# A change to a kernel

A Trainium2 kernel in raw Bass. Each change is traced through the code before it is run; then its result is given, and at the end why.

## The inputs

From the reference program:

~~~python
D_MODEL = 1024
BATCH = 1
SEQ = 1024
DEPTH = 1
DEC_BATCH = 1
DEC_SEQ = 32
PAST_LEN = 256
CHUNK = 64
N_META = 16
HEAD_DIM = 64
A_HEADS = 8
A_KV_HEADS = 2
A_GROUP = A_HEADS // A_KV_HEADS
A_WINDOW = 128
A_WIN_CHUNKS = A_WINDOW // CHUNK
B_HEADS = 8
SB_BLOCK = 128
ROPE_THETA = 10000.0
N_GROUPS = 4
EXPERTS_PER_GROUP = 8
N_EXPERTS = N_GROUPS * EXPERTS_PER_GROUP
TOP_K = 2
D_EXPERT = 512
MOE_BLOCK = 128
LN_EPS = 1e-5
NEG_INF = -1e30
ALPHA = (2 * DEPTH) ** 0.25
BETA_INIT = (8 * DEPTH) ** -0.25
A_Q = A_HEADS * HEAD_DIM
A_KV = A_KV_HEADS * HEAD_DIM
B_W = B_HEADS * HEAD_DIM
OFF_QA = 0
OFF_KA = OFF_QA + A_Q
OFF_VA = OFF_KA + A_KV
OFF_QB = OFF_VA + A_KV
OFF_KB = OFF_QB + B_W
OFF_VB = OFF_KB + B_W
OFF_GA = OFF_VB + B_W
OFF_GB = OFF_GA + D_MODEL
IN_W = OFF_GB + D_MODEL
kernel_name = 'hybrid_swa_sink_stickbreak_hmoe_stream'
~~~

The reference program's inputs, by name, type and shape:

~~~text
x_prompt: float32 [1, 1024, 1024]
x_sample: float32 [1, 32, 1024]
cache_a_k: float32 [1, 1, 128, 2, 64]
cache_a_v: float32 [1, 1, 128, 2, 64]
cache_b_k: float32 [1, 1, 256, 8, 64]
cache_b_v: float32 [1, 1, 256, 8, 64]
meta_tokens: float32 [16, 1024]
w_in: float32 [1, 1024, 4352]
attn_sinks: float32 [1, 8]
w_oa: float32 [1, 512, 1024]
w_ob: float32 [1, 512, 1024]
w_out: float32 [1, 1024, 1024]
ln1_g: float32 [1, 1024]
ln1_b: float32 [1, 1024]
w_router_group: float32 [1, 1024, 4]
b_router_group: float32 [1, 4]
w_router_expert: float32 [1, 1024, 32]
b_router_expert: float32 [1, 32]
w_gate: float32 [1, 32, 1024, 512]
w_up: float32 [1, 32, 1024, 512]
w_down: float32 [1, 32, 512, 1024]
ln2_g: float32 [1, 1024]
ln2_b: float32 [1, 1024]
~~~

## The kernel

This version passes the check below. Parts that the changes do not touch are left out, as marked.

~~~python
from contextlib import ExitStack
import concourse.bass as bass
from concourse import mybir
ALU = mybir.AluOpType
ACT = mybir.ActivationFunctionType
AX = mybir.AxisListType
F32 = mybir.dt.float32
F32R = mybir.dt.float32r
I32 = mybir.dt.int32
U32 = mybir.dt.uint32
P = 128
D = 1024
SEQ, DEC, META, PAST = 1024, 32, 16, 256
TOK = SEQ + DEC + META
LIVE = SEQ + DEC
SAM, MET = SEQ, SEQ + DEC
KD = D // P
HD = 64
NH = 8
PAIRS = NH // 2
NT = SEQ // P
AWIN = 128
NE, NG, EPG = 32, 4, 8
DE = 512
MAXBLK = NE + 2 * LIVE // P
# ... lines 26 to 30 left out
C_QA, C_KA, C_VA, C_QB, C_KB, C_VB = 0, 4, 5, 6, 10, 14
NCH = 18
# ... lines 33 to 45 left out
Z_A, TURN_A, OUT_A, FILL = 3, 1, 0, 5
# ... lines 47 to 52 left out
UNITS = [(p, i, lo, hi) for p in range(PAIRS) for i in range(NT) for lo, hi in PIECES[i]]
NUNIT = len(UNITS)
UPP = NUNIT // PAIRS
BW = META + 3 * P
SKEYS = META + PAST + DEC
MROW = 32
MCOLS = HD + META
def width(n):
    return SKEYS if n == NUNIT else P * (UNITS[n][3] - UNITS[n][2]) + (META if UNITS[n][2] == 0 else 0)
def opens(n):
    return n == NUNIT or UNITS[n][3] == UNITS[n][1] + 1
def closes(n):
# ... lines 65 to 75 stand in the diff
NGATE = 2 * KD
NTHIRD = 3 * NGATE
LATE = 3
# ... lines 79 to 89 stand in the diff
NR = NG + NE
GC = KD * DE
SILU_SET = "silu_and_others"
NCOL = NE * NTL
BATCH = [(0, 4), (4, 6), (6, NTL)]
TB = 4
RING = 4
PLACES = 64
# ... lines 98 to 112 left out
def build(nc, io):
    with ExitStack() as ctx:
# ... lines 115 to 120 left out
        class Region:
            def __init__(self, base):
                self.at = base
            def take(self, name, shape, dt=F32):
                n = 4
                for k in shape[1:]:
                    n *= k
                t = nc.alloc_sbuf_tensor_at(name, shape, dt, offset=self.at)
                self.at += (n + 31) // 32 * 32
                assert self.at <= limit, (name, self.at, limit)
                return t
            def split(self, name, shape):
                hi = self.take(name + "_hi", shape, F32R)
                raw = nc.alloc_sbuf_tensor_at(name + "_raw", shape, F32, offset=self.at)
                return raw, hi, self.take(name + "_lo", shape, F32R)
        ps = ctx.enter_context(nc.psum_tensor("ps", [P, 8, 512], F32))
        keep = Region((nc.sbuf_base + 31) // 32 * 32)
        const = keep.take("const", [P, K_N])
        ident, ntri, nones, sup, ones, _, rot = (const[:, k:k + P] for k in range(0, 7 * P, P))
# ... lines 140 to 149 left out
        U = r.take("U", [P, NCH, TOK])
# ... lines 151 to 178 left out
        assert a_keys.at <= work - (NCH - C_QB) * TOK * 4
# ... lines 180 to 182 left out
        vn = r.take("vn", [P, NT, P])
        vall_m = r.take("vall_m", [META, PAIRS, P])
        vall_s = r.take("vall_s", [DEC, PAIRS, P])
# ... lines 186 to 194 stand in the diff
        def u_at(c):
            return nc_u + c * TOK * 4
        nc_u = work - NCH * TOK * 4
        cv_b = nc.alloc_sbuf_tensor_at("cv_b", [P, 2, PAIRS * P], F32, offset=u_at(C_KB))
        ck_b = nc.alloc_sbuf_tensor_at("ck_b", [P, PAIRS, PAST], F32, offset=u_at(C_VB))
        oa_lo = nc.alloc_sbuf_tensor_at("oa_lo", [P, 4, TOK], F32R, offset=u_at(C_QA))
        ob_lo = nc.alloc_sbuf_tensor_at("ob_lo", [P, 4, TOK], F32R, offset=u_at(C_QB))
# ... lines 202 to 215 left out
        assert r.at <= nc_u
# ... lines 217 to 219 left out
        seen = [r.take(f"seen{n}", [P, NE]) for n in range(len(BATCH) + 1)]
        assert r.at <= nc_u
        r = Region(nc_u)
# ... lines 223 to 229 stand in the diff
        xn = [r.take(f"xn{n}", [P, D]) for n in range(2)]
        hT = r.take("hT", [P, KD, P])
# ... lines 232 to 239 stand in the diff
        ms_hi[0], ms_lo[0] = (r.take(f"ms_{n}0", [P, KD, P], F32R) for n in ("hi", "lo"))
        g2 = r.take("g2", [P, D])
        b2 = r.take("b2", [P, D])
        wr = r.take("wr", [P, KD, NR])
# ... lines 244 to 246 left out
        gcol = r.take("gcol", [P, KD])
        bcol = r.take("bcol", [P, KD])
# ... lines 249 to 274 left out
        last_blk = r.take("last_blk", [1, NE], I32)
# ... lines 276 to 311 left out
        def s(name):
            if name not in sems:
                sems[name] = sem(name)
            return sems[name]
# ... lines 316 to 323 left out
        def _(sp):
# ... lines 325 to 337 left out
            for k in range(2, NCH):
                sp.wait_ge(s("u_mm"), 3 * (k - 1))
                sp.dma_start(wraw[k % 2][:], io["w_u"][CHUNKS[k]]).then_inc(s(f"w_in{k % 2}"), 16)
                if k == FIRST + 1:
                    sp.wait_ge(s("u_out"), 3)
                    sp.dma_start(io["vat"], U[:, C_VA, SEQ - AWIN:MET]).then_inc(s("a_stored"), 16)
                    sp.wait_ge(s("rope_done"), 3)
                    sp.dma_start(io["kat"], U[:, C_KA, SEQ - AWIN:MET]).then_inc(s("a_stored"), 16)
# ... lines 346 to 351 left out
            sp.dma_start(io["kvb"], U[:, C_KB:NCH, 0:MET]).then_inc(s("b_stored"), 16)
# ... lines 353 to 356 left out
            sp.wait_ge(s("b_turn"), TURN_OF_V[0] + 1)
# ... lines 358 to 374 left out
            sp.wait_ge(s("b_out"), NT * PAIRS)
# ... lines 376 to 450 left out
        def _(pe):
# ... lines 452 to 493 left out
            pe.transpose(ps[0:META, OUT_A, P:2 * P], U[:, C_VA, MET:TOK], ident).then_inc(s("va_tr"), 1)
# ... lines 495 to 500 left out
            def a_scores(n):
                i, m = divmod(n, PAIRS)
                W, w = a_width(n), max(i - 1, 0)
# ... lines 504 to 509 left out
                for q, k in ((qah, kah), (qal, kah), (qah, kal)):
                    for g in range(2):
                        rows = slice(HD * g, HD * g + HD)
# ... lines 513 to 515 left out
            def as_scores():
# ... lines 517 to 520 left out
                for g in range(2):
                    rows = slice(HD * g, HD * g + HD)
# ... lines 523 to 528 left out
            def a_turn(n):
# ... lines 530 to 539 left out
                pe.transpose(a_block(2 * nb)[0:MCOLS, :], prob_m[n % 2][:], ident).then_inc(s("a_turn"), 1)
# ... lines 541 to 550 left out
            def a_values(n):
# ... lines 552 to 555 left out
                for t in range(nb):
                    for g in range(2):
                        rows, x = slice(HD * g, HD * g + HD), pts[:, P * (2 * t + g):P * (2 * t + g) + P]
                        pe.matmul(ps[rows, OUT_A, 0:P], van[:, i - nb + 1 + t, rows], x, start=t == 0, stop=False,
                                  skip_group_check=True)
                for g in range(2):
                    rows = slice(HD * g, HD * g + HD)
# ... lines 563 to 566 left out
            def as_values():
# ... lines 568 to 570 left out
                for k, v in enumerate((cv_a, van_m, van_s)):
                    for g in range(2):
                        rows = slice(HD * g, HD * g + HD)
# ... lines 574 to 596 left out
            def b_block(k):
                return ps[:, 4 + k // 4, P * (k % 4):P * (k % 4) + P]
            def b_scores(n):
                p, i, lo, hi = UNITS[n]
                W, k0 = width(n), META + P * lo if lo else 0
                if n >= 2:
                    pe.wait_ge(s("b_keep"), n - 1)
                if n % UPP == 0:
                    pe.wait_ge(s("b_lokq"), 3 * p + 5 if p else 3)
                if n == EARLY // P:
                    pe.wait_ge(s("b_lokq"), 5)
                for q, k in ((qh, kh), (ql, kh), (qh, kl)):
                    for a in range(2):
                        rows = slice(HD * a, HD * a + HD)
                        last = pe.matmul(ps[:, 2 * (n % 2) + a, 0:W], q[rows, P * i:P * i + P], k[rows, k0:k0 + W],
                                         start=q is qh and k is kh, stop=k is kl, skip_group_check=True)
                last.then_inc(s("b_z"), 1)
            def b_turn_values(p):
                pe.wait_ge(s("b_turned"), TURN_OF_V[p])
                for t in range(NT):
                    last = pe.transpose(b_block(t), U[:, C_VB + p, P * t:P * t + P], ident)
                last.then_inc(s("b_turn"), 1)
            def b_turn(n):
                p, i, lo, hi = UNITS[n]
                off = 0 if lo else META
                pe.wait_ge(s("b_w"), n + 1)
# ... lines 623 to 653 stand in the diff
                n = NUNIT
                pe.wait_ge(s("b_keep"), n - 1)
                pe.wait_ge(s("cache_in"), 16 * 4)
                pe.wait_ge(s("s_q"), 1)
                for a in range(2):
                    rows = slice(HD * a, HD * a + HD)
                    for m in range(PAIRS):
                        o = ps[DEC * m:DEC * m + DEC, 2 * (n % 2) + a, :]
                        q = qs[rows, m, :]
                        pe.matmul(o[:, 0:META], q, U[rows, C_KB + m, MET:TOK], start=True, stop=True,
                                  tile_position=(HD * a, DEC * m), skip_group_check=True)
                        pe.matmul(o[:, META:META + PAST], q, ck_b[rows, m, :], start=False, stop=True,
                                  tile_position=(HD * a, DEC * m), skip_group_check=True)
                        pe.matmul(o[:, META + PAST:SKEYS], q, U[rows, C_KB + m, SAM:MET], start=False, stop=False,
                                  tile_position=(HD * a, DEC * m), skip_group_check=True)
                    last = pe.matmul(ps[:, 2 * (n % 2) + a, META + PAST:SKEYS], smask[:, 0:P], ident[0:DEC, 0:DEC],
                                     start=False, stop=True, skip_group_check=True)
                last.then_inc(s("b_z"), 1)
            def s_turn():
                n = NUNIT
# ... lines 674 to 680 stand in the diff
                    last = pe.transpose(b_block(4 * a + 3)[0:DEC, :], w[:, META + PAST:SKEYS], ident)
                last.then_inc(s("b_turn"), 1)
# ... lines 683 to 689 stand in the diff
                        h = 2 * m + a
                        o = ps[rows, OUT_B, DEC * m:DEC * m + DEC]
# ... lines 692 to 698 stand in the diff
                f, part = divmod(g, QUARTERS)
                c, j = divmod(f, 3)
                cols = slice(TW * j, TW * j + TW)
                o = ps[:, gate_bank(f), 0:TW]
                if part == 0:
                    if j == 0:
                        pe.wait_ge(s("gate_split"), c + 1)
                    if f == 0:
                        pe.wait_ge(s("b_vsmall_out"), 2 + 2 * PAIRS)
                    elif gate_bank(f) == GATE_B:
                        pe.wait_ge(s("gate_sig"), f)
                for k in range(KD // QUARTERS * part, KD // QUARTERS * (part + 1)):
                    pe.matmul(o, ghi[c % 2][:, k, :], xh[:, k, cols], start=k == 0, stop=False, skip_group_check=True)
                    pe.matmul(o, ghi[c % 2][:, k, :], xl[:, k, cols], start=False, stop=False, skip_group_check=True)
                    last = pe.matmul(o, glo[c % 2][:, k, :], xh[:, k, cols], start=False, stop=k == KD - 1,
                                     skip_group_check=True)
                if part == QUARTERS - 1:
                    last.then_inc(s("gate_mm"), 1)
# ... lines 717 to 739 stand in the diff
                gate_quarter(g)
            def mix_third(i, j):
                q, cols = 3 * i + j, slice(TW * j, TW * j + TW)
# ... lines 743 to 745 left out
                for w, (hi, lo) in enumerate(((oa_hi, oa_lo), (ob_hi, ob_lo))):
# ... lines 747 to 766 left out
            def turn_gains():
                pe.wait_ge(s("ln1_in"), 16 * 2)
                for n, g in enumerate((g1, b1)):
                    for k in range(KD):
                        last = pe.transpose(ps[:, 6 + n, k:k + 1], g[0:1, P * k:P * k + P], ident[0:1, 0:1])
# ... lines 772 to 778 stand in the diff
            def route_logits(t):
                M = rows_of(t)
                pe.wait_ge(s("hT_out"), 2 * t + 2)
# ... lines 782 to 935 left out
        def _(act):
            act.preload_act_table_set("natural_log_exp_and_others")
            for k in range(KD):
                act.wait_ge(s(f"k_in{k}"), 16)
                act.activation(xh[:, k, :], xraw[:, k, :], ACT.Copy).then_inc(s("x_hi"), 1)
                if k < 2:
                    act.wait_ge(s(f"w_in{k}"), 16)
                    act.activation(whi[k][:], wraw[k][:], ACT.Copy).then_inc(s("w_hi"), 1)
            def evacuate(k, j):
                a, b = TCUT[j], TCUT[j + 1]
                act.wait_ge(s("u_mm"), 3 * k + j + 1)
                act.activation(U[:, CHUNKS[k], a:b], ps[:, fill_bank(k, j), 0:b - a], ACT.Copy).then_inc(s("u_out"), 1)
# ... lines 948 to 959 left out
            for j in range(2):
                act.activation(van[:, 4 * j:4 * j + 4, :], ps[:, TURN_A + j, :].rearrange("p (t c) -> p t c", t=4),
                               ACT.Copy).then_inc(s("va_out"), 1)
            act.activation(van_s[:], ps[0:DEC, OUT_A, 0:P], ACT.Copy).then_inc(s("va_out"), 1)
            act.activation(van_m[:], ps[0:META, OUT_A, P:2 * P], ACT.Copy).then_inc(s("va_out"), 1)
            act.wait_ge(s("blank"), 1)
            act.activation(van_z[0:META, 0:HD], ps[0:META, OUT_A, P:P + HD], ACT.Copy).then_inc(s("va_out"), 1)
            act.activation(van_z[MROW:MROW + META, HD:P], ps[MROW:MROW + META, OUT_A, HD:P], ACT.Copy
                           ).then_inc(s("va_out"), 1)
            def a_stage_q(i):
                if i >= 2:
                    act.wait_ge(s("a_z"), PAIRS * (i - 1))
                act.activation(qah[i % 2][:], U[:, C_QA:C_QA + 4, P * i:P * i + P], ACT.Copy).then_inc(s("a_qhi"), 1)
# ... lines 973 to 980 left out
            def a_drain(n):
# ... lines 982 to 985 left out
                act.activation(pts[:, 0:P * k], ps[:, TURN_A:TURN_A + 2, :].rearrange("p b c -> p (b c)")[:, 0:P * k],
                               ACT.Copy).then_inc(s("a_turned"), 1)
# ... lines 988 to 1004 left out
            def stage_kq(p, c0=0, c1=SEQ):
                if c0 == 0:
                    act.activation(kh[:, 0:META], U[:, C_KB + p, MET:TOK], ACT.Copy).then_inc(s("b_hikq"), 1)
                act.activation(kh[:, META + c0:META + c1], U[:, C_KB + p, c0:c1], ACT.Copy).then_inc(s("b_hikq"), 1)
                act.activation(qh[:, c0:c1], U[:, C_QB + p, c0:c1], ACT.Copy, scale=SCALE).then_inc(s("b_hikq"), 1)
            def weigh(n):
# ... lines 1011 to 1017 stand in the diff
            def drain_turn(n):
# ... lines 1019 to 1027 stand in the diff
                    act.wait_ge(s("b_pv"), UPP * p)
                act.activation(vn[:].rearrange("p t c -> p (t c)"), turned(NT), ACT.Copy
                               ).then_inc(s("b_turned"), 1)
            def gate_sigmoid(f):
                act.wait_ge(s("gate_mm"), f + 1)
                if f >= 2:
                    act.wait_ge(s(f"gate_put{f % 2}"), 16 * (f // 2))
                act.activation(sgt[f % 2][:], ps[:, gate_bank(f), 0:TW], ACT.Sigmoid).then_inc(s("gate_sig"), 1)
            def gate_round(c):
                act.wait_ge(s(f"gate_in{c % 2}"), 16 * (c // 2) + 16)
                act.activation(ghi[c % 2][:], graw[c % 2][:], ACT.Copy).then_inc(s("gate_hi"), 1)
# ... lines 1039 to 1045 left out
            drain_values(0)
            weigh(0)
            act.wait_ge(s("blank"), 5 + PAIRS)
            for p in range(PAIRS):
                for a in range(2):
                    rows, cols = slice(MROW * a, MROW * a + META), slice(HD * a, HD * a + HD)
# ... lines 1052 to 1075 stand in the diff
            for a in range(2):
                rows = slice(HD * a, HD * a + HD)
                act.activation(U[rows, C_QB:C_QB + PAIRS, SAM:MET],
                               ps[rows, OUT_B, 0:PAIRS * DEC].rearrange("p (m q) -> p m q", m=PAIRS), ACT.Copy
                               ).then_inc(s("s_out"), 1)
            act.wait_ge(s("s_out"), 2)
            def mix_round(i):
                act.wait_ge(s(f"mix_in{i % 2}"), 16 * (i // 2) + 16)
                act.activation(mhi[i % 2][:], mraw[i % 2][:], ACT.Copy).then_inc(s("mix_hi"), 1)
            act.activation(oa_hi[:, :, 0:LIVE], U[:, C_QA:C_QA + 4, 0:LIVE], ACT.Copy).then_inc(s("oa_hi"), 1)
            mix_round(0)
            act.activation(ob_hi[:, :, 0:LIVE], U[:, C_QB:C_QB + 4, 0:LIVE], ACT.Copy).then_inc(s("oa_hi"), 1)
# ... lines 1088 to 1090 left out
            for i in range(KD):
# ... lines 1092 to 1094 left out
                act.activation(ohi[:, i, :], oraw[:, i, :], ACT.Copy).then_inc(s("o_hi"), 1)
            def ms_round(t):
# ... lines 1097 to 1099 left out
                act.activation(ms_hi[n][:, :, 0:M], mT[:, :, P * t:P * t + M], ACT.Copy).then_inc(s("ms_hi"), 1)
# ... lines 1101 to 1130 left out
            def drain_y(done):
                act.wait_ge(s("w_used2"), 2 * done)
                act.wait_ge(s("give_step"), 2 * done - 1)
                for c in range(2):
                    act.activation(yb[:, 512 * c:512 * c + 512], ps[:, 5 + c, :], ACT.Copy).then_inc(s("y_read"), 1)
            def round_third(n, e, pieces=range(4)):
                for q in pieces:
# ... lines 1138 to 1140 left out
                    act.activation(e_hi[n][:, c], e_raw[n][:, c], ACT.Copy).then_inc(s("d_hi" if n == 2 else "e_hi"), 1)
# ... lines 1142 to 1145 left out
            def round_x(b):
                act.wait_ge(s("xb_tr"), b + 1)
                for c in range(2):
                    act.activation(xb_hi[:, 4 * c:4 * c + 4, :], ps[:, 2 + c, :].rearrange("p (k m) -> p k m", k=4),
                                   ACT.Copy).then_inc(s("xb_hi"), 1)
            def round_h(half, b):
                act.wait_ge(s("hb_tr"), 2 * b + (half + 1))
# ... lines 1153 to 1161 stand in the diff
                if not first:
                    round_third(2, e, range(2))
# ... lines 1164 to 1174 stand in the diff
                        silu(0, more)
                        round_h(0, more)
                        silu(1, more)
                        round_x(more + 1)
                        round_h(1, more)
            round_third(2, 0)
            hT_drain(NTL - 1)
            round_third(0, 0)
            round_third(1, 0, range(2))
            route_exp(2)
# ... lines 1185 to 1197 stand in the diff
                M, v, f = rows_of(ORDER[j]), mv[j % 2], yg[j % YB]
                act.wait_ge(s("y_sum"), j + 1)
                act.activation(v[0:M, 1:2], v[0:M, 0:1], ACT.Copy, scale=-1.0 / D).then_inc(s("y_mean"), 1)
# ... lines 1201 to 1209 left out
        def _(dve):
# ... lines 1211 to 1263 left out
            def a_soft(n):
                W, st, e, z = a_width(n), stat[n % 2], prob[n % 2], ps[:, Z_A:Z_A + 2, 0:a_width(n)]
# ... lines 1266 to 1270 left out
                if n == NUA:
                    dve.tensor_copy(e[:, :, 0:W], z).then_inc(s("a_mask"), 1)
                else:
                    dve.tensor_tensor(e[:, :, 0:W], z, amask[:, BAND - W:BAND].rearrange("p (o k) -> p o k", o=1
                                      ).to_broadcast([P, 2, W]), ALU.add).then_inc(s("a_mask"), 1)
                dve.wait_ge(s("a_mask"), n + 1)
                dve.tensor_reduce(st[:, 0, :], e[:, :, 0:W], AX.X, ALU.max).then_inc(s("a_max"), 1)
# ... lines 1278 to 1282 left out
            def a_norm(n):
                st, W = stat[n % 2], a_width(n)
# ... lines 1285 to 1297 left out
            def a_take(n):
# ... lines 1299 to 1302 left out
                else:
                    i, m = divmod(n, PAIRS)
                    dve.tensor_copy(U[:, C_QA + m, P * i:P * i + P], ps[:, OUT_A, 0:P]).then_inc(s("a_out"), 1)
# ... lines 1306 to 1316 left out
            def stage_rest(p, c0=0, c1=SEQ):
                done = 3 * p + 3 if p else 1
                if c0:
                    done = 3
                else:
                    dve.wait_ge(s("b_hikq"), done)
                    dve.tensor_tensor(kl[:, 0:META], U[:, C_KB + p, MET:TOK], as_f32(kh[:, 0:META]), ALU.subtract
                                      ).then_inc(s("b_lokq"), 1)
                k = slice(META + c0, META + c1)
                dve.wait_ge(s("b_hikq"), done + 1)
                dve.tensor_tensor(kl[:, k], U[:, C_KB + p, c0:c1], as_f32(kh[:, k]), ALU.subtract
                                  ).then_inc(s("b_lokq"), 1)
                dve.wait_ge(s("b_hikq"), done + 2)
                dve.scalar_tensor_tensor(out=ql[:, c0:c1], in0=U[:, C_QB + p, c0:c1], scalar=SCALE,
                                         in1=as_f32(qh[:, c0:c1]), op0=ALU.mult, op1=ALU.subtract
                                         ).then_inc(s("b_lokq"), 1)
            def sticks(n):
                W, x = width(n), left[n % 2]
# ... lines 1335 to 1339 left out
                if not opens(n):
                    dve.wait_ge(s("b_scan"), 2 * n)
                    first = BW - width(n - 1)
                    dve.tensor_copy(x[:, :, BW:BW + 1], left[(n - 1) % 2][:, :, first:first + 1]
                                    ).then_inc(s("b_carry"), 1)
                elif refills(n):
                    dve.memset(x[:, :, BW:BW + 1], 1.0).then_inc(s("b_carry"), 1)
                for a in range(2):
                    k = keep_b[n % 2][:, a, 0:W][:, ::-1]
                    start = 1.0 if opens(n) else left[(n - 1) % 2][:, a, first:first + 1]
                    floor, over = (later[:, BW - W:BW][:, ::-1], ALU.max) if opens(n) and n < NUNIT else (k, ALU.bypass)
                    dve.tensor_tensor_scan(x[:, a, BW - W:BW][:, ::-1], k, floor, start, ALU.mult, over
# ... lines 1352 to 1372 stand in the diff
            dve.memset(left[1][:, :, BW:BW + 1], 1.0).then_inc(s("b_carry"), 1)
            def gate_rest(c):
                dve.wait_ge(s("gate_hi"), c + 1)
                dve.tensor_tensor(glo[c % 2][:], graw[c % 2][:], as_f32(ghi[c % 2][:]), ALU.subtract
# ... lines 1377 to 1392 stand in the diff
                dve.tensor_tensor(mlo[i % 2][:], mraw[i % 2][:], as_f32(mhi[i % 2][:]), ALU.subtract
                                  ).then_inc(s("mix_split"), 1)
            for n, (hi, lo, c) in enumerate(((oa_hi, oa_lo, C_QA), (ob_hi, ob_lo, C_QB))):
                dve.wait_ge(s("oa_hi"), n + 1)
                dve.tensor_tensor(lo[:, :, 0:LIVE], U[:, c:c + 4, 0:LIVE], as_f32(hi[:, :, 0:LIVE]), ALU.subtract
# ... lines 1398 to 1400 left out
            def mix_of(i, j):
# ... lines 1402 to 1404 left out
                if q == 0:
                    dve.wait_ge(s("gate_mm"), NTHIRD)
# ... lines 1407 to 1463 left out
            def gain_routes():
                dve.wait_ge(s("wr_in"), 16 * 2)
                dve.wait_ge(s("gain_tr"), 1)
# ... lines 1467 to 1473 stand in the diff
            def take_sums():
                dve.wait_ge(s("wr_sum"), 1)
# ... lines 1476 to 1545 left out
            def place(b):
                t0, t1 = BATCH[b]
                T, t = t1 - t0, slice(t0, t1)
                at = ps[:, 6, PLACES:PLACES + NE * T].rearrange("p (t o e) -> p t o e", t=T, o=1)
# ... lines 1550 to 1561 left out
            def mark(n0, n1):
                for n in range(n0, n1):
                    t, k, M = n // 2, n % 2, rows_of(n // 2)
                    if n >= RING:
                        dve.wait_ge(s("r_filled"), n - RING + 1)
# ... lines 1567 to 1582 left out
            def rest_third(n, e, pieces=range(4)):
                for q in pieces:
                    if n == 2:
                        dve.wait_ge(s("d_hi"), 4 * e + (q + 1))
                    else:
                        dve.wait_ge(s("e_hi"), 8 * e + (4 * n + q + 1))
                    c = slice(PIECE * q, PIECE * q + PIECE)
                    dve.tensor_tensor(e_lo[n][:, c], e_raw[n][:, c], as_f32(e_hi[n][:, c]), ALU.subtract
                                      ).then_inc(s("d_split" if n == 2 else "e_split"), 1)
# ... lines 1592 to 1622 left out
            dve.wait_ge(s("h_done"), NT)
# ... lines 1624 to 1634 left out
            dve.tensor_scalar(tokens[:], rank_i[:], 1, None, ALU.arith_shift_right).then_inc(s("tokens"), 1)
# ... lines 1636 to 1641 left out
            dve.tensor_scalar(last_blk[:], total[0:1, :], -1.0, None, ALU.add).then_inc(s("plan"), 1)
# ... lines 1643 to 1653 left out
            dve.tensor_copy(blk_i[:, 0, :], ps[0:1, 1, 0:MAXBLK + 2]).then_inc(s("plan"), 1)
# ... lines 1655 to 1670 left out
            def rest_h(half, b):
                dve.wait_ge(s("hb_hi"), 2 * b + (half + 1))
                dve.tensor_tensor(hb_lo[:, 2 * half:2 * half + 2, :],
# ... lines 1674 to 1692 stand in the diff
                        rest_h(0, more)
                        hidden(1, more, False)
                        rest_x(more + 1)
                        rest_h(1, more)
            rest_x(0)
            rest_third(1, 0)
# ... lines 1699 to 1703 left out
            rest_third(2, 0, range(3, 4))
            hidden(1, 0, True)
            rest_x(1)
            rest_h(1, 0)
# ... lines 1708 to 1718 stand in the diff
                M = rows_of(t)
                last = dve.tensor_scalar(share[0:M, t, 0:M], ident[0:M, 0:M], prow[0:M, t, 1:2], None, ALU.mult)
# ... lines 1721 to 1737 left out
            def settle_rows(j):
# ... lines 1739 to 1741 left out
                dve.wait_ge(s("gained"), NT + j + 1)
# ... lines 1743 to 1755 left out
        def _(pool):
# ... lines 1757 to 1760 left out
            pool.tensor_copy(qas_s[:], U[:, C_QA:C_QA + 4, SAM:MET]).then_inc(s("as_staged"), 1)
# ... lines 1762 to 1768 left out
            pool.memset(later[:, 0:BW - P], 0.0).then_inc(s("b_later"), 1)
            pool.tensor_tensor(later[:, BW - P:BW], sup, ident, ALU.add).then_inc(s("b_later"), 1)
# ... lines 1771 to 1798 left out
            def fetch(b, first):
                if not first:
# ... lines 1801 to 1804 left out
                    pool.tensor_copy(idx[:, 0:1], tokens[:, bass.ds(column, 1)]).then_inc(s("idx_set"), 1)
# ... lines 1806 to 1813 left out
            def give(done):
                column = pool.value_load(blk_i[0:1, 1, bass.ds(done - 1, 1)], min_val=0, max_val=NE * NTL - 1)
                pool.tensor_copy(idx[:, 1:2], dest[:, bass.ds(column, 1)]).then_inc(s("idx_out"), 1)
# ... lines 1817 to 1825 left out
            pool.wait_ge(s("tokens"), 1)
# ... lines 1827 to 1921 left out
~~~

## The check

Each version is built for the chip and then run in the instruction-level simulator with its race detector on. The run must end, and the outputs must be finite and agree with the reference within bounds. A version can fail by a data race, a semaphore race, a deadlock, NaN or inf, wrong values, a read of memory that it has not written, or a refusal by the build. The simulator fills memory that was never written with NaN and refuses most reads of bytes that still belong to an earlier tile.

## Change 1, to the kernel above

~~~diff
--- before.py
+++ after.py
@@ -65,11 +65,11 @@
     return n == NUNIT or UNITS[n][2] == 0
 def refills(n):
     return not opens(n) or (n >= 2 and not opens(n - 2))
-TURNS = [("v", 0)]
+TURNS = []
 for _n in range(NUNIT):
+    if _n % UPP == 0:
+        TURNS.append(("v", _n // UPP))
     TURNS.append(("w", _n))
-    if _n and _n % UPP == 0:
-        TURNS.append(("v", _n // UPP))
 TURNS.append(("w", NUNIT))
 TURN_OF_W = {n: k for k, (what, n) in enumerate(TURNS) if what == "w"}
 TURN_OF_V = {p: k for k, (what, p) in enumerate(TURNS) if what == "v"}
@@ -79,11 +79,34 @@
 OUT_B, GATE_B = 6, 7
 QUARTERS = 4
 EARLY = 2 * P
-CYCLE = 4
-PIECES_BY = {0: ((), (0, 1, 2)), 1: ((3,), (4, 5)), 2: ((6, 7), (8,)), 3: ((9,), (10, 11))}
-assert NUNIT // CYCLE * 3 == NTHIRD - LATE and NUNIT % CYCLE == 0
-def gate_pieces(n, late):
-    return [3 * QUARTERS * (n // CYCLE) + k for k in PIECES_BY[n % CYCLE][late]]
+GROUPS = []
+for _n in range(NUNIT + 1):
+    if _n < NUNIT and (_n % UPP == 0 or len(GROUPS[-1]) == 2):
+        GROUPS.append([])
+    GROUPS[-1].append(_n)
+NGROUP = len(GROUPS)
+SLOTS_OF = [[2] * (len(_group) + 1) for _group in GROUPS]
+SLOTS_OF[(UPP - 1) // 2][0] = 0
+SLOTS_OF[-1] = [0, 2, 0]
+assert sum(map(sum, SLOTS_OF)) == QUARTERS * (NTHIRD - LATE)
+def gate_pieces(g, k):
+    first = sum(map(sum, SLOTS_OF[:g])) + sum(SLOTS_OF[g][:k])
+    return range(first, first + SLOTS_OF[g][k])
+def gates_ending(g, k):
+    return [q // QUARTERS for q in gate_pieces(g, k) if q % QUARTERS == QUARTERS - 1]
+def units_after(g):
+    return GROUPS[g + 1] if g + 1 < NGROUP else []
+def starts_pair(g):
+    return g > 0 and GROUPS[g][0] % UPP == 0
+def stages_pair(g):
+    return units_after(g)[-1:] != [NUNIT] and [n % UPP for n in units_after(g)[-1:]] == [UPP - 1]
+ROUND_AT, _due = {}, []
+for _g in range(NGROUP):
+    for _k in range(len(GROUPS[_g]) + 1):
+        _due += [f // 3 + 1 for f in gates_ending(_g, _k) if f % 3 == 0 and f // 3 + 1 < NGATE]
+        if _due and _k < max(1, len(units_after(_g))):
+            ROUND_AT[_g, _k] = _due.pop(0)
+assert not _due and len(ROUND_AT) == NGATE - 1
 def gate_bank(f):
     return GATE_B if f < NTHIRD - 2 else 4 + f - (NTHIRD - 2)
 NTL = NT + 1
@@ -186,9 +209,8 @@
         vz = [const[:, K_NTRI:K_NTRI + P], const[:, K_NONES:K_NONES + P], r.take("vz2", [P, P]), r.take("vz3", [P, P])]
         wgt_m = [const[:, K_MASK + BW:K_MASK + BW + MCOLS], r.take("wgt_m1", [P, MCOLS])]
         keep_b = [r.take(f"keep{n}", [P, 2, BW]) for n in range(2)]
-        wgt = [r.take(f"wgt{n}", [P, 2, BW]) for n in range(2)]
         left = [r.take(f"left{n}", [P, 2, BW + 1]) for n in range(2)]
-        wt = r.take("wt", [P, 8 * P])
+        wt = [r.take(f"wt{n}", [P, 8 * P]) for n in range(2)]
         qs = r.take("qs", [P, PAIRS, DEC])
         graw, ghi, glo = zip(*[r.split(f"wgate{n}", [P, KD, P]) for n in range(2)])
         sgt = [r.take(f"sgt{n}", [P, TW]) for n in range(2)]
@@ -223,7 +245,7 @@
         hkeep = r.take("hkeep", [P, NTL, D])
         moe_small = r.at
         b1 = r.take("b1", [P, D])
-        at_slot = [r.take(f"at_slot{n}", [P, P]) for n in range(RING)]
+        at_slot = [r.take(f"at_slot{n}", [P, P], F32R) for n in range(RING)]
         posx = r.take("posx", [P, TB, 2, NE])
         assert r.at <= moe_small + 2 * 4096
         ms_hi, ms_lo = ([None, r.take(f"ms_{n}1", [P, KD, P], F32R)] for n in ("hi", "lo"))
@@ -232,8 +254,9 @@
         g1 = r.take("g1", [P, D])
         assert r.at <= work
         tokens = r.take("tokens", [P, NCOL], I32)
+        wr_b = tokens[:].bitcast(F32).rearrange("p (k c) -> p k c", k=KD)
         ring_at = r.at
-        at_col = [r.take(f"at_col{n}", [P, NCOL]) for n in range(RING)]
+        at_col = [r.take(f"at_col{n}", [P, NCOL], F32R) for n in range(RING)]
         count = r.take("count", [P, NCOL])
         assert r.at <= work
         r = Region(after_m)
@@ -623,31 +646,31 @@
                 pe.wait_ge(s("b_turned"), TURN_OF_W[n])
                 for t in range(hi - lo):
                     for a in range(2):
-                        last = pe.transpose(b_block(2 * t + a), wgt[n % 2][:, a, off + P * t:off + P * t + P], ident)
+                        last = pe.transpose(b_block(2 * t + a), keep_b[n % 2][:, a, off + P * t:off + P * t + P],
+                                            ident)
                 if lo == 0:
                     last = pe.transpose(b_block(2 * hi)[0:MCOLS, :], wgt_m[n % 2][:, :], ident)
                 last.then_inc(s("b_turn"), 1)
             def b_values(n):
                 p, i, lo, hi = UNITS[n]
                 tile = NT * p + i
+                out = slice(P * (tile % 2), P * (tile % 2) + P)
                 pe.wait_ge(s("b_turned"), TURN_OF_W[n] + 1)
-                if n % UPP == 0:
-                    pe.wait_ge(s("b_turned"), TURN_OF_V[p] + 1)
                 if n == 0:
                     pe.wait_ge(s("b_vsmall_out"), 2 + 2 * PAIRS)
-                if opens(n) and tile:
-                    pe.wait_ge(s("b_out"), tile)
+                if opens(n) and tile >= 2:
+                    pe.wait_ge(s("b_out"), tile - 1)
                 for t in range(hi - lo):
                     for a in range(2):
                         rows = slice(HD * a, HD * a + HD)
-                        x = wt[:, P * (2 * t + a):P * (2 * t + a) + P]
-                        last = pe.matmul(ps[rows, OUT_B, 0:P], vn[:, lo + t, rows], x, start=opens(n) and t == 0,
+                        x = wt[n % 2][:, P * (2 * t + a):P * (2 * t + a) + P]
+                        last = pe.matmul(ps[rows, OUT_B, out], vn[:, lo + t, rows], x, start=opens(n) and t == 0,
                                          stop=False, skip_group_check=True)
                 if lo == 0:
                     for a in range(2):
                         rows = slice(HD * a, HD * a + HD)
-                        last = pe.matmul(ps[rows, OUT_B, 0:P], vz[p][0:MCOLS, rows],
-                                         wt[0:MCOLS, P * 2 * hi:P * 2 * hi + P], start=False, stop=True,
+                        last = pe.matmul(ps[rows, OUT_B, out], vz[p][0:MCOLS, rows],
+                                         wt[n % 2][0:MCOLS, P * 2 * hi:P * 2 * hi + P], start=False, stop=True,
                                          skip_group_check=True)
                 last.then_inc(s("b_pv"), 1)
             def s_scores():
@@ -674,7 +697,7 @@
                 pe.wait_ge(s("b_w"), n + 1)
                 pe.wait_ge(s("b_turned"), TURN_OF_W[n])
                 for a in range(2):
-                    w = wgt[n % 2][:, a, :]
+                    w = keep_b[n % 2][:, a, :]
                     pe.transpose(b_block(4 * a), w[:, META:META + P], ident)
                     pe.transpose(b_block(4 * a + 1), w[:, META + P:META + PAST], ident)
                     pe.transpose(b_block(4 * a + 2)[0:META, :], w[:, 0:META], ident)
@@ -683,7 +706,7 @@
             def s_values():
                 n = NUNIT
                 pe.wait_ge(s("b_turned"), TURN_OF_W[n] + 1)
-                pe.wait_ge(s("b_out"), NT * PAIRS)
+                pe.wait_ge(s("b_out"), NT * PAIRS - 1)
                 for a in range(2):
                     rows = slice(HD * a, HD * a + HD)
                     for m in range(PAIRS):
@@ -692,7 +715,7 @@
                         for k, v in enumerate((cv_b[:, 0, HD * h:HD * h + HD], cv_b[:, 1, HD * h:HD * h + HD],
                                                vall_m[:, m, rows], vall_s[:, m, rows])):
                             at = P * (4 * a + k) + DEC * m
-                            x = wt[0:(P, P, META, DEC)[k], at:at + DEC]
+                            x = wt[n % 2][0:(P, P, META, DEC)[k], at:at + DEC]
                             last = pe.matmul(o, v, x, start=k == 0, stop=k == 3, skip_group_check=True)
                 last.then_inc(s("b_pv"), 1)
             def gate_quarter(g):
@@ -717,23 +740,26 @@
             b_turn_values(0)
             b_scores(0)
             b_scores(1)
-            for n in range(NUNIT):
-                if n + 2 < NUNIT and (n + 2) % UPP:
-                    b_scores(n + 2)
-                if n + 2 == NUNIT:
-                    s_scores()
-                for g in gate_pieces(n, 0):
-                    gate_quarter(g)
-                b_turn(n)
-                if n:
-                    b_values(n - 1)
-                for g in gate_pieces(n, 1):
-                    gate_quarter(g)
-                if n and n % UPP == 0:
-                    b_turn_values(n // UPP)
-                if n + 2 < NUNIT and (n + 2) % UPP == 0:
-                    b_scores(n + 2)
-            s_turn()
+            for g, group in enumerate(GROUPS):
+                if g:
+                    for n in GROUPS[g - 1]:
+                        b_values(n)
+                for n in units_after(g):
+                    if n < NUNIT:
+                        b_scores(n)
+                    else:
+                        s_scores()
+                if starts_pair(g):
+                    b_turn_values(group[0] // UPP)
+                for k, n in enumerate(group):
+                    for q in gate_pieces(g, k):
+                        gate_quarter(q)
+                    if n < NUNIT:
+                        b_turn(n)
+                    else:
+                        s_turn()
+                for q in gate_pieces(g, len(group)):
+                    gate_quarter(q)
             b_values(NUNIT - 1)
             s_values()
             for g in range(QUARTERS * (NTHIRD - LATE), QUARTERS * NTHIRD):
@@ -772,7 +798,7 @@
                 last.then_inc(s("gain_tr"), 1)
             def route_sums():
                 pe.wait_ge(s("wr_gain"), 2)
-                for n, w in enumerate((wr, at_col[0][:].rearrange("p (k c) -> p k c", k=KD))):
+                for n, w in enumerate((wr, wr_b)):
                     for k in range(KD):
                         last = pe.matmul(ps[:, 6 + n, 0:NR], ones, w[:, k, :], start=k == 0, stop=k == KD - 1)
                 last.then_inc(s("wr_sum"), 1)
@@ -1011,7 +1037,7 @@
                 W, z = width(n), ps[:, 2 * (n % 2):2 * (n % 2) + 2, 0:width(n)]
                 act.wait_ge(s("b_z"), n + 1)
                 if n >= 2:
-                    act.wait_ge(s("b_scan"), 2 * n - 2)
+                    act.wait_ge(s("b_turn"), TURN_OF_W[n - 2] + 1)
                 act.activation(keep_b[n % 2][:, :, 0:W], z, ACT.Sigmoid, scale=-1.0).then_inc(s("b_keep"), 1)
             def turned(k):
                 return ps[:, 4:6, :].rearrange("p b c -> p (b c)")[:, 0:P * k]
@@ -1019,9 +1045,9 @@
                 p, i, lo, hi = UNITS[n]
                 k = 2 * (hi - lo) + (lo == 0)
                 act.wait_ge(s("b_turn"), TURN_OF_W[n] + 1)
-                if n:
-                    act.wait_ge(s("b_pv"), n)
-                act.activation(wt[:, 0:P * k], turned(k), ACT.Copy).then_inc(s("b_turned"), 1)
+                if n >= 2:
+                    act.wait_ge(s("b_pv"), n - 1)
+                act.activation(wt[n % 2][:, 0:P * k], turned(k), ACT.Copy).then_inc(s("b_turned"), 1)
             def drain_values(p):
                 act.wait_ge(s("b_turn"), TURN_OF_V[p] + 1)
                 if p:
@@ -1052,24 +1078,32 @@
                     act.activation(vz[p][rows, cols], ps[rows, 6 + a, P * p + HD * a:P * p + HD * a + HD], ACT.Copy
                                    ).then_inc(s("b_vsmall_out"), 1)
             gate_round(0)
-            for n in range(NUNIT):
-                weigh(n + 1)
-                if n % UPP == UPP - 3 and n + 3 < NUNIT:
-                    act.wait_ge(s("b_z"), n + 3)
-                    stage_kq(n // UPP + 1)
-                c, j = divmod(n, CYCLE)
-                if j in (1, 2):
-                    gate_sigmoid(3 * c + j - 1)
-                drain_turn(n)
-                if j == 3:
-                    gate_sigmoid(3 * c + 2)
-                if j == 1 and c + 1 < NGATE:
-                    gate_round(c + 1)
-                if n and n % UPP == 0:
-                    drain_values(n // UPP)
-            act.wait_ge(s("b_turn"), TURN_OF_W[NUNIT] + 1)
-            act.wait_ge(s("b_pv"), NUNIT)
-            act.activation(wt[:], turned(8), ACT.Copy).then_inc(s("b_turned"), 1)
+            weigh(1)
+            def drain_sample():
+                act.wait_ge(s("b_turn"), TURN_OF_W[NUNIT] + 1)
+                act.wait_ge(s("b_pv"), NUNIT - 1)
+                act.activation(wt[NUNIT % 2][:], turned(8), ACT.Copy).then_inc(s("b_turned"), 1)
+            for g, group in enumerate(GROUPS):
+                after = units_after(g)
+                if stages_pair(g):
+                    act.wait_ge(s("b_z"), after[-1] + 1)
+                    stage_kq(after[-1] // UPP + 1)
+                if starts_pair(g):
+                    drain_values(group[0] // UPP)
+                for k in range(max(len(group), len(after))):
+                    for f in gates_ending(g, k) if k < len(group) else ():
+                        gate_sigmoid(f)
+                    if k < len(group):
+                        if group[k] < NUNIT:
+                            drain_turn(group[k])
+                        else:
+                            drain_sample()
+                    if k < len(after):
+                        weigh(after[k])
+                    if (g, k) in ROUND_AT:
+                        gate_round(ROUND_AT[g, k])
+                for f in gates_ending(g, len(group)):
+                    gate_sigmoid(f)
             act.wait_ge(s("b_out"), NT * PAIRS)
             act.wait_ge(s("b_stored"), 16)
             act.wait_ge(s("b_pv"), NUNIT + 1)
@@ -1153,9 +1187,13 @@
                 act.activation(hb_hi[:, 2 * half:2 * half + 2, :],
                                ps[:, 4, HH * half:HH * half + HH].rearrange("p (k m) -> p k m", k=2), ACT.Copy
                                ).then_inc(s("hb_hi"), 1)
-            def new_expert(b, e, first):
+            def last_of(e):
+                return act.value_load(last_blk[0:1, bass.ds(e, 1)], min_val=0, max_val=MAXBLK - 1)
+            def new_expert(e, first):
+                b = 0
                 if not first:
                     round_third(0, e)
+                    b = act.value_load(last_blk[0:1, bass.ds(e - 1, 1)], min_val=0, max_val=MAXBLK - 2) + 1
                     drain_y(b)
                     round_third(1, e)
                 silu(0, b)
@@ -1164,11 +1202,12 @@
                 round_h(0, b)
                 if not first:
                     round_third(2, e, range(2, 4))
+                    last = last_of(e)
                 silu(1, b)
                 round_x(b + 1)
                 round_h(1, b)
-            def more_blocks(e, b):
-                last = act.value_load(last_blk[0:1, bass.ds(e, 1)], min_val=0, max_val=MAXBLK - 1)
+                return (None if first else last), b
+            def more_blocks(last, b):
                 with act.If(last > b):
                     with act.Fori(b + 1, last + 1) as more:
                         drain_y(more)
@@ -1185,13 +1224,11 @@
             round_third(1, 0, range(2, 4))
             act.preload_act_table_set(SILU_SET)
             round_x(0)
-            new_expert(0, 0, True)
+            new_expert(0, True)
             act.wait_ge(s("plan"), 3)
-            more_blocks(0, 0)
+            more_blocks(last_of(0), 0)
             with act.Fori(1, NE) as e:
-                b = act.value_load(last_blk[0:1, bass.ds(e - 1, 1)], min_val=0, max_val=MAXBLK - 2) + 1
-                new_expert(b, e, False)
-                more_blocks(e, b)
+                more_blocks(*new_expert(e, False))
             nb = act.value_load(last_blk[0:1, NE - 1:NE], min_val=NE - 1, max_val=MAXBLK - 1) + 1
             drain_y(nb)
             def moments(j):
@@ -1352,21 +1389,20 @@
                                            ).then_inc(s("b_scan"), 1)
                 dve.wait_ge(s("b_scan"), 2 * n + 2)
                 dve.wait_ge(s("b_carry"), sum(refills(k) for k in range(n + 1)) + 1)
-                if n >= 2:
-                    dve.wait_ge(s("b_turn"), TURN_OF_W[n - 2] + 1)
                 w0 = META if n < NUNIT and closes(n) else 0
                 if w0:
                     if n < 2:
                         dve.wait_ge(s("blank"), 5)
                     dve.tensor_tensor(wgt_m[n % 2].rearrange("p (a c) -> p a c", c=META)[:, 0:3:2, :],
                                       x[:, :, BW + 1 - W:BW + 1 - W + META], x[:, :, BW - W:BW - W + META], ALU.subtract)
-                dve.tensor_tensor(wgt[n % 2][:, :, w0:W], x[:, :, BW + 1 - W + w0:BW + 1], x[:, :, BW - W + w0:BW],
+                dve.tensor_tensor(keep_b[n % 2][:, :, w0:W], x[:, :, BW + 1 - W + w0:BW + 1], x[:, :, BW - W + w0:BW],
                                   ALU.subtract).then_inc(s("b_w"), 1)
             def drain_of(n):
                 p, i, lo, hi = UNITS[n]
                 tile = NT * p + i
                 dve.wait_ge(s("b_pv"), n + 1)
-                dve.tensor_copy(U[:, C_QB + p, P * i:P * i + P], ps[:, OUT_B, 0:P]).then_inc(s("b_out"), 1)
+                dve.tensor_copy(U[:, C_QB + p, P * i:P * i + P], ps[:, OUT_B, P * (tile % 2):P * (tile % 2) + P]
+                                ).then_inc(s("b_out"), 1)
             dve.tensor_scalar(qs[:], U[:, C_QB:C_QB + PAIRS, SAM:MET], SCALE, None, ALU.mult
                               ).then_inc(s("s_q"), 1)
             dve.memset(left[0][:, :, BW:BW + 1], 1.0)
@@ -1377,16 +1413,19 @@
                                   ).then_inc(s("gate_split"), 1)
             stage_rest(0, 0, EARLY)
             stage_rest(0, EARLY, SEQ)
-            for n in range(NUNIT + 1):
-                sticks(n)
-                if n == 0:
-                    gate_rest(0)
-                if n >= 2 and closes(n - 2):
-                    drain_of(n - 2)
-                if n % UPP == UPP - 2 and n < NUNIT - UPP:
-                    stage_rest(n // UPP + 1)
-                if n % CYCLE == CYCLE - 1 and n < NUNIT:
-                    gate_rest(n // CYCLE + 1)
+            sticks(0)
+            gate_rest(0)
+            sticks(1)
+            for g in range(NGROUP):
+                for n in GROUPS[g - 1] if g else ():
+                    if closes(n):
+                        drain_of(n)
+                if stages_pair(g):
+                    stage_rest(units_after(g)[-1] // UPP + 1)
+                for k, n in enumerate(units_after(g)):
+                    sticks(n)
+                    if (g, k) in ROUND_AT:
+                        gate_rest(ROUND_AT[g, k])
             drain_of(NUNIT - 1)
             def mix_rest(i):
                 dve.wait_ge(s("mix_hi"), i + 1)
@@ -1467,7 +1506,7 @@
                 for n, c in enumerate((gcol, bcol)):
                     last = dve.tensor_copy(c[:], ps[:, 6 + n, 0:KD])
                 link(last)
-                for x, c, n in ((at_col[0][:].rearrange("p (k c) -> p k c", k=KD), bcol, 1), (wr, gcol, 2)):
+                for x, c, n in ((wr_b, bcol, 1), (wr, gcol, 2)):
                     dve.tensor_tensor(x[:], wr[:], c[:].rearrange("p (k o) -> p k o", o=1).to_broadcast([P, KD, NR]),
                                       ALU.mult).then_inc(s("wr_gain"), 1)
                     dve.wait_ge(s("wr_gain"), n)
@@ -1674,19 +1713,23 @@
                                   ps[:, 4, HH * half:HH * half + HH].rearrange("p (k m) -> p k m", k=2),
                                   as_f32(hb_hi[:, 2 * half:2 * half + 2, :]), ALU.subtract
                                   ).then_inc(s("hb_split"), 1)
-            def new_expert(b, e):
+            def new_expert(e):
                 rest_third(0, e)
+                b = dve.value_load(last_blk[0:1, bass.ds(e - 1, 1)], min_val=0, max_val=MAXBLK - 2) + 1
                 rest_third(1, e)
                 hidden(0, b, False)
                 rest_third(2, e, range(1))
                 rest_h(0, b)
-                rest_third(2, e, range(1, 2))
+                rest_third(2, e, range(1, 3))
                 hidden(1, b, False)
-                rest_third(2, e, range(2, 4))
+                last = last_of(e)
+                rest_third(2, e, range(3, 4))
                 rest_h(1, b)
                 rest_x(b + 1)
-            def more_blocks(e, b):
-                last = dve.value_load(last_blk[0:1, bass.ds(e, 1)], min_val=0, max_val=MAXBLK - 1)
+                return last, b
+            def last_of(e):
+                return dve.value_load(last_blk[0:1, bass.ds(e, 1)], min_val=0, max_val=MAXBLK - 1)
+            def more_blocks(last, b):
                 with dve.If(last > b):
                     with dve.Fori(b + 1, last + 1) as more:
                         hidden(0, more, False)
@@ -1708,11 +1751,9 @@
             dve.tensor_scalar(pad[:], ranks, 0.0, spare[:, 0:1], ALU.is_equal, ALU.mult)
             link(dve.tensor_scalar(rank_f[:], ranks, 1.0, -1.0, ALU.max, ALU.add))
             dve.tensor_tensor(dest[:], rank_f[:], pad[:], ALU.add).then_inc(s("dests"), 1)
-            more_blocks(0, 0)
+            more_blocks(last_of(0), 0)
             with dve.Fori(1, NE) as e:
-                b = dve.value_load(last_blk[0:1, bass.ds(e - 1, 1)], min_val=0, max_val=MAXBLK - 2) + 1
-                new_expert(b, e)
-                more_blocks(e, b)
+                more_blocks(*new_expert(e))
             nb = dve.value_load(last_blk[0:1, NE - 1:NE], min_val=NE - 1, max_val=MAXBLK - 1) + 1
             dve.wait_ge(s("w_used2"), nb * 2)
             for t in ORDER:
~~~

### Trace

1. Hunks in order.
 - TURNS: ("v", p) now precedes the first "w" of its pair.
 - GROUPS, SLOTS_OF, ROUND_AT replace the four-unit CYCLE.
 - `wgt` goes; weights land in `keep_b`; `wt` becomes two buffers.
 - `at_slot`, `at_col` become F32R; `wr_b` views `tokens`.
 - b_turn, s_turn read `keep_b`; b_values uses halves of PSUM bank OUT_B = 6 by `tile % 2`, with a `b_out` wait weaker by one; s_values likewise.
 - The PE, ACT and DVE loops run by group.
 - weigh waits on `b_turn` instead of `b_scan`; drain_turn waits `b_pv >= n - 1`.
 - sticks loses its `b_turn` wait; drain_of reads the half.
 - new_expert and more_blocks move their value loads.

2. Counts. PIECES is left out, but the old assertion `NUNIT // CYCLE * 3 == NTHIRD - LATE` gives NUNIT = 60, since NTHIRD = 48 and 45 / 3 = 15 cycles. UPP = 15. Each pair has groups of sizes 2,2,2,2,2,2,2,1; the last group is [59, 60]. NGROUP = 32. Slots: 46 per pair for three pairs, minus 2 at group 7, plus 42 + 2 in the last pair, total 180 = 4 * 45. The assertion holds.

3. ROUND_AT. Does every round have a matching DVE site? f = 42 ends at quarter 171, slot (29, 2), which carries to (30, 0); `units_after(30)` is [59, 60], so DVE runs it. Group 31, where DVE has no site, gets none. There are 15 rounds, so the assertion holds. f = 33 ends at (23, 1), so ACT runs gate_round(12) before gate_sigmoid(33). It overwrites `ghi[0]`, last read by f = 32, whose gate_sigmoid already waited `gate_mm >= 33`. The `gate_in` feed on SP is left out; the printed graw, ghi and glo accesses impose no cycle.

4. Turn order. TURN_OF_V[1] = 16. b_turn_values(1) in group 8 waits `b_turned >= 16`, which is v0 plus w0..w14; ACT finished w14 in group 7. drain_values(1) waits `b_pv >= 15`, and PE issues b_values(14) first in group 8. The removed wait on TURN_OF_V[p] + 1 is implied by TURN_OF_W[n] + 1, now larger. Closed.

5. Does weigh deadlock? weigh(2) waits TURN_OF_W[0] + 1 = 2 on `b_turn`; ACT issues it after drain_turn(0), which waited for the same value. weigh(16) in group 7 at k = 1 waits for b_turn(14), issued by PE in that group after b_scores(15), (16). Those need `b_keep` 14 and 15, that is weigh(13) and weigh(14), from groups 5 and 6. b_scores(15) also needs `b_lokq >= 8`: 5 from pair 0 plus 3 from stage_rest(1) in group 6. weigh(60) in group 30 needs b_turn(58), issued there. No cycle.

6. keep_b in place. The scans read `keep_b`; `dve.wait_ge(s("b_scan"), 2 * n + 2)` comes before the subtraction that writes it. The subtraction's inputs come from `left`. PE reads after `b_w >= n + 1`, and ACT rewrites after b_turn(n). wgt_m lost its direct wait, and the head of sticks is left out; the scan needs keep_b(n) from weigh(n), which itself waited for b_turn(n - 2). Closed, provided the omitted head holds the `b_keep` wait.

7. wt. drain_turn(n) writes `wt[n % 2]` after `b_pv >= n - 1`, so b_values(n - 2), the last reader, is complete. drain_sample writes wt[0] after `b_pv >= 59`; unit 58 was the last user. s_values reads wt[60 % 2] = wt[0]. Closed.

8. OUT_B. Units 0 and 1 are tiles 0 and 1, each opening and closing. In group 1, PE runs b_values(0), then b_values(1). The second writes `ps[rows, OUT_B, out]` with out = 128:256. Its waits are `b_turned >= TURN_OF_W[1] + 1` and `if opens(n) and tile >= 2`, which is not taken. DVE drain_of(0) starts at `b_pv >= 1` and reads `ps[:, OUT_B, 0:128]`. Is there any edge from drain_of(0) to b_values(1)? b_turned for unit 1 comes from ACT, which waits on b_turn and, for n >= 2, b_pv; none follows `b_out`. So PE may write bank 6 while DVE reads bank 6 in the same quadrants.

9. Are disjoint columns enough? Bytes do not overlap, and the tile-2 reuse is covered by `b_out >= tile - 1`. The Trainium skill's PSUM page says a TensorE write and a VectorE read in one bank and one 32-partition quadrant collide even at disjoint columns, raise PSUM_COLLISION and can return wrong data; its rule is to guard by bank and quadrant. Both accesses cover all four quadrants. The old wait `b_out >= tile` closed this. A middle trip behaves alike: tile 10 waits `b_out >= 9`, leaving the read of tile 9 unordered. Last: s_values waits `b_out >= 31` and writes columns 0:128 while drain_of(59) may still read 128:256.

10. Written bits in the same bank. start=True clears the whole bank in its quadrants, both halves included. Tiles are accumulated one after another on PE, so when a tile opens the other half takes no more additions. Data is untouched by the clear. Values stay right apart from the collision.

11. Key staging. ACT waits `b_z >= 15` before stage_kq(1) in group 6, so the last reader of kh and qh is done. DVE stage_rest(1) waits `b_hikq`. In group 30 stages_pair is false because the last following unit is NUNIT. Closed.

12. wr_b: NCOL = 32 * 9 = 288 = 8 * 36, and both dtypes have 4 bytes. gain_routes writes it, route_sums reads it after `wr_gain >= 2`, and take_sums waits `wr_sum`. What lies beneath `tokens` earlier is partly left out. The writers and matmuls of at_slot and at_col are left out; both matmul-style ring buffers change dtype together.

13. Experts. DVE rest_third(2) piece 2 now precedes hidden(1). ACT issues pieces 2 and 3 after round_h(0) and before silu(1), so no cycle appears. On ACT, last_of(0) is called after `plan >= 3`; later experts run after that wait. Closed.

14. The handshakes balance on the printed lines. The one unguarded pair is the PE write and DVE read of bank 6, present from the first group on every schedule as an absent ordering. The forecast is a PSUM bank conflict between b_values(1) and drain_of(0). The remaining doubt is whether disjoint halves of one bank are reported by the race detector; if they are tolerated, nothing else printed fails.

Verdict before the run: it fails with a data race (chance of passing: 40 in 100).

### Result

The version failed with a data race.

~~~text
PsumBankConflict: PSUM bank conflict (core 0): DVE READ(ps) and the earlier PE WRITE(ps) both use PSUM bank 6, partitions 0-31, and nothing orders them: the earlier instruction is PE instruction #1960 and engine DVE is only synchronized with PE instructions through #1955.
Prior Instruction I-2876 :  PE Matmult out=[dt.float32@ps_set+3200:[[4096, 64], [1, 128]]] in=[dt.float32@wt1_104_set+512:[[1024, 80], [1, 128]], dt.float32@const_49_set+128:[[1483, 80], [1, 64]]] start_tensor_calc=False stop_tensor_calc=True tile_size=(128, 64) tile_position=(0, 0) 
Current Instruction I-9421 : DVE TensorCopy wait:S[b_pv]>=1 out=[dt.float32@U_55_set+6432:[[19296, 128], [1, 128]]] in=[dt.float32@ps_set+3072:[[4096, 128], [1, 128]]]  update:S[b_out]++1
~~~

## Trying a fix

Steps 8 and 9 found it: `drain_of(0)` reads offset 3072 after `b_pv >= 1` (PE #1955), while #1960, `b_values(1)`'s fifth matmul, writes 3200, both bank 6. The two weakened `b_out` waits must count every earlier tile, in `b_values` and `s_values`.

~~~diff
--- before.py
+++ after.py
@@ -659,6 +659,6 @@
                 if n == 0:
                     pe.wait_ge(s("b_vsmall_out"), 2 + 2 * PAIRS)
-                if opens(n) and tile >= 2:
-                    pe.wait_ge(s("b_out"), tile - 1)
+                if opens(n) and tile:
+                    pe.wait_ge(s("b_out"), tile)
                 for t in range(hi - lo):
                     for a in range(2):
@@ -707,5 +707,5 @@
                 n = NUNIT
                 pe.wait_ge(s("b_turned"), TURN_OF_W[n] + 1)
-                pe.wait_ge(s("b_out"), NT * PAIRS - 1)
+                pe.wait_ge(s("b_out"), NT * PAIRS)
                 for a in range(2):
                     rows = slice(HD * a, HD * a + HD)
~~~

Every opening write to bank 6 now follows the previous tile's read. The new risk is a cycle: in group 1 PE waits for `drain_of(0)`, behind DVE's `sticks(2)` and `sticks(3)`. Those need only scores and turns that PE issued in group 0, so none appears; later groups and `drain_of(59)` before `s_values` go alike. Left-out SP waits and the later `F32R` and expert edits, which the first stop hid, remain the doubt. Chance of passing: 80 in 100.

The patched version passed the check.

The run confirms that the printed waits clear the check; the patched version was not run on a chip. The patch cures the fault, and gives up the overlap of a tile's drain with the next tile's values, so the two halves of bank 6 no longer buy it. No run tested the `s_values` hunk alone. "Those need only scores and turns" is false: `weigh(3)`, before `sticks(3)`, stands behind `gate_sigmoid(0)`, which needs gate quarters 0 to 3. `gate_rest(1)` also comes before `drain_of(0)` on DVE, and it waits for `gate_round(1)`, which needs the left-out `gate_in` feed. PE issues those quarters in group 0 too, so the printed lines still hold no cycle.

## Why change 1 failed

The rule that decides the case is the PSUM page's: order accesses by bank and quadrant, not by address. Before the change `pe.wait_ge(s("b_out"), tile)` protected these lines, and `NT * PAIRS` protected `s_values`.

A chip is exposed too (not run): the page reports PSUM_COLLISION and wrong reads for a TensorE write beside a VectorE read, even at disjoint columns.

The trace in hindsight. The verdict was right. Steps 8 and 9 decided it and hold: the missing edge, and that disjoint columns do not help.

The first run settles the doubt in step 14, whether the checker tolerates two halves of one bank: it does not. Step 6 rested on the left-out head of `sticks`, step 3 on the left-out `gate_in` feed, step 12 on left-out users of the ring buffers, and step 13 on left-out lines of `round_third`. The patched version keeps the weights in `keep_b`, the two `wt` buffers, the halves of bank 6, and the `F32R` and expert edits, so these cleared the check with the stronger waits.

To carry over. When a change lets two engines use different columns of one PSUM bank, check that their accesses are still ordered wherever they share a bank and quadrant, because disjoint columns do not separate them.
